# A change to a kernel

A Trainium2 kernel in Tile. Each change is traced through the code before it is run; then its result is given, and at the end why.

## The inputs

From the reference program:

~~~python
D_MODEL = 1024
BATCH = 1
SEQ = 1024
DEPTH = 2
N_META = 16
D_MIX = 1024
FOURIER_HEADS = 4
FOURIER_HEAD_DIM = 64
D_FOURIER = FOURIER_HEADS * FOURIER_HEAD_DIM
POOL_WINDOWS = (2, 4, 8, 16)
N_POOL_GROUPS = 4
POOL_GROUP_DIM = 64
D_POOL = N_POOL_GROUPS * POOL_GROUP_DIM
MLA_HEADS = 4
QK_NOPE_DIM = 128
QK_ROPE_DIM = 64
V_HEAD_DIM = 128
D_ATTN = MLA_HEADS * V_HEAD_DIM
Q_LORA_RANK = 384
KV_LORA_RANK = 256
ROPE_THETA = 10000.0
QUERY_BLOCK = 128
NORM_EPS = 1e-6
IN_SIZES = (D_FOURIER, D_FOURIER, D_POOL, D_POOL, Q_LORA_RANK, KV_LORA_RANK, QK_ROPE_DIM, D_ATTN)
D_IN = 2 * D_FOURIER + 2 * D_POOL + Q_LORA_RANK + KV_LORA_RANK + QK_ROPE_DIM + D_ATTN
DEPTH_2 = 1
PLE_DIM = 256
N_BRANCHES = 4
BRANCH_WIDTH = D_MODEL // 4
HEAD_DIM = 64
N_HEADS = BRANCH_WIDTH // HEAD_DIM
S5_GROUP_CH = 16
S5_GROUPS = BRANCH_WIDTH // S5_GROUP_CH
S5_STATE = 64
RWKV_DECAY_LORA = 64
RWKV_AAA_LORA = 64
RWKV_GATE_LORA = 128
D_FF = 4 * D_MODEL
QBLOCK = 128
LN_EPS = 1e-5
def setup_inputs(seed=0):
    out = dict(first_inputs(seed))
    for name, value in second_inputs(seed + 1).items():
        if name != "x":
            out[name + "_2"] = value
    return out
def setup_inputs(seed=0):
    import zlib
    import numpy as np
    out = dict(_drawn_inputs(seed))
    spreads = {}
    factors = {'q_norm_w': 3.501, 'kv_norm_w': 2.747}
    for name, (base, spread) in spreads.items():
        noise = np.random.default_rng([zlib.crc32(name.encode()), seed]).standard_normal(out[name].shape)
        drawn = base * np.exp(spread * noise) if base else spread * noise
        out[name] = __import__('jax').numpy.asarray(drawn.astype(out[name].dtype))
    for name, factor in factors.items():
        out[name] = (out[name] * factor).astype(out[name].dtype)
    return out
~~~

## The kernel

This version passes the check below. Parts that the changes do not touch are left out, as marked.

~~~python
import math
from contextlib import ExitStack, contextmanager
import numpy as np
import concourse.bacc as bacc
import concourse.bass as bass
import concourse.tile as tile
from concourse import bass_utils, mybir
from concourse.masks import make_identity
from concourse._compat import with_exitstack
F32 = mybir.dt.float32
F32R = mybir.dt.float32r
AF = mybir.ActivationFunctionType
# ... lines 13 to 16 left out
P = 128
NM = 16
L1 = 1040
LP = 1044
CH = 348
W = 1048
NCHUNK = [(0, 348), (348, 348), (696, 348)]
TCHUNK = [(0, 512), (512, 512)]
# ... lines 25 to 27 left out
ALPHA = 2.0**0.25
MLP_CHUNKS = (5, 5, 5, 5, 6, 6)
LAST_CHUNKS = [(0, 512), (512, 256), (768, 256)]
NSLOT = 29
NTEMP = 11
NWEIGHT = 6
NLOAD = 2
class Core:
    def __init__(self, ctx, tc):
        self.tc = tc
        self.nc = tc.nc
        self.pool = ctx.enter_context(tc.tile_pool(name="slots", bufs=NSLOT))
        self.cp = ctx.enter_context(tc.tile_pool(name="consts", bufs=1))
# ... lines 41 to 47 stand in the diff
        self.ones = self.cp.tile([P, P], F32, name="ones")
        nc.vector.memset(self.ones, 1.0)
        self.eps = {}
        for v in (1e-6, 1e-5, 64e-5, 0.0):
            self.eps[v] = self.cp.tile([P, 1], F32, name=self.nm("eps"))
            nc.vector.memset(self.eps[v], v)
    @contextmanager
    def phase(self, name):
        old = self.cp
        with self.tc.tile_pool(name=name, bufs=1) as self.cp:
            yield
        self.cp = old
# ... lines 60 to 62 left out
    def slot(self, s, dt=F32):
        return self.pool.tile([P, W], dt, tag="s", name=self.nm(s), bufs=NSLOT)
    def temp(self, s, dt=F32):
        return self.pool.tile([P, W], dt, tag="t", name=self.nm(s), bufs=NTEMP)
    def side(self, s, dt=F32):
        return self.pool.tile([P, W], dt, tag="l", name=self.nm(s), bufs=NLOAD)
    def bank(self, s):
        return self.psum.tile([P, 512], F32, tag="b", name=self.nm(s), bufs=8)
    def load(self, s, ap):
        t = self.side(s)
        self.nc.sync.dma_start(out=t[:, : ap.shape[-1]], in_=ap)
        return t
    def feed(self, us):
        self.debt += us
        while self.filler is not None and self.debt > 0:
            t = next(self.filler, None)
            if t is None:
# ... lines 80 to 89 stand in the diff
        nc.vector.tensor_tensor(lo, src, hi.bitcast(F32), ALU.subtract)
    def split_new(self, s, src, n, new=None):
        new = new or self.slot
        hi = new(s + "h", F32R)
        lo = new(s + "l", F32R)
        self.split(hi[:, :n], lo[:, :n], src[:, :n])
        return hi, lo
    def weight(self, s, ap):
        part, k, m = ap.shape
        n = k * m
# ... lines 100 to 106 stand in the diff
        )
    def mm3(self, out, a, b, start, stop):
        mm = self.nc.tensor.matmul
        mm(out, a[0], b[0], start=start, stop=False)
        mm(out, a[0], b[1], start=False, stop=False)
        mm(out, a[1], b[0], start=False, stop=stop)
    def proj(self, w, x, chunks, evac, off=0):
        wh, wl = w
        for c, (lo, n) in enumerate(chunks):
            o = self.bank("pj")[: wh.shape[2], :n]
            t = slice(off + lo, off + lo + n)
            for k, (xh, xl) in enumerate(x):
                self.mm3(o, (wh[:, k, :], wl[:, k, :]), (xh[:, t], xl[:, t]), k == 0, k == len(x) - 1)
            evac(c, lo, n, o)
    def proj_side_by_side(self, ws, x, chunks, evacs, off=0, before=None):
        outs = [[self.bank("pj")[: w[0].shape[2], :n] for _, n in chunks] for w in ws]
        for k in range(len(x)):
            xh, xl = x[k]
            for (wh, wl), out in zip(ws, outs):
                for o, (lo, n) in zip(out, chunks):
                    t = slice(off + lo, off + lo + n)
                    self.mm3(o, (wh[:, k, :], wl[:, k, :]), (xh[:, t], xl[:, t]), k == 0, k == len(x) - 1)
        if before is not None:
            before()
        for out, evac in zip(outs, evacs):
            for c, (lo, n) in enumerate(chunks):
                evac(c, lo, n, out[c])
    def squares(self, tiles, n, off=0):
        nc = self.nc
        acc = None
        for t in tiles:
            sq = self.temp("sq")
            nc.scalar.activation(sq[:, :n], t[:, off : off + n], AF.Square)
            if acc is None:
                acc = sq
            else:
                nc.vector.tensor_tensor(acc[:, :n], acc[:, :n], sq[:, :n], ALU.add)
        return acc
    def inv_root(self, dst, acc, n, d, eps, floor=None, heads=None):
        nc = self.nc
        e = 1 if heads is None else 2
        m = P if n % P == 0 else KT
        nt = n // m
        r = self.cp.tile([P, 2 * 9], F32, tag="ir", name=self.nm("ir"), bufs=2)
        ps = self.bank("ms")
        for j in range(nt):
            rhs = self.ones[:, 0:1] if heads is None else heads
            nc.tensor.matmul(ps[:m, j * e : (j + 1) * e], acc[:, j * m : (j + 1) * m], rhs, start=True, stop=True)
        nc.scalar.activation(r[:m, : nt * e], ps[:m, : nt * e], AF.Sqrt, bias=self.eps[eps][:m], scale=1.0 / d)
        if floor is not None:
            nc.vector.tensor_scalar(r[:m, : nt * e], r[:m, : nt * e], floor, None, ALU.max)
        nc.vector.reciprocal(r[:m, : nt * e], r[:m, : nt * e])
        if heads is not None:
# ... lines 160 to 163 left out
        for j0 in range(0, nt, per):
            ps = self.bank("mb")
            k = min(per, nt - j0)
            for j in range(j0, j0 + k):
                o = ps[:, (j - j0) * m : (j - j0 + 1) * m]
                lhs = r[:m, j : j + 1].to_broadcast([m, P]) if heads is None else dst[:, j * P : (j + 1) * P]
                nc.tensor.matmul(o, lhs, self.ident[:m, :m], start=True, stop=True)
            nc.scalar.copy(dst[:, j0 * m : j0 * m + k * m], ps[:, : k * m])
class Fourier:
    def __init__(self, c, a, l):
# ... lines 174 to 178 left out
        self.cw = c.cp.tile([P, 512], F32, name=c.nm("fcw"), tag="fcw")
        for t in range(2):
# ... lines 181 to 189 left out
            nc.scalar.copy(self.cw[:, t * 256 : (t + 1) * 256], ps[:, :256])
        self.folds = []
    def fold(self, x):
# ... lines 193 to 197 left out
        nc.vector.tensor_tensor(m_[:, 1:520], x[:, 1:520], x[:, 1039:520:-1], ALU.subtract)
# ... lines 199 to 201 left out
        for i, (src, op) in enumerate(((p_, ALU.add), (m_, ALU.subtract), (p_, ALU.subtract), (m_, ALU.add))):
# ... lines 203 to 207 left out
        self.folds.append(f)
    def finish(self, gate):
        c, nc, a = self.c, self.c.nc, self.a
        y = [c.temp("fy") for t in range(2)]
        for par in range(2):
# ... lines 213 to 216 left out
            for n in range(3):
                tb = c.temp("ftb", F32R)
                nc.gpsimd.dma_start(out=tb[:87, :1048], in_=a["fourier_tab"][par, n])
                tabs.append(tb)
            for n in range(3):
# ... lines 222 to 231 left out
                c.split(z[n][0][:87], z[n][1][:87], ps[:87])
            for t in range(2):
# ... lines 234 to 245 left out
                b = c.cp.tile([P, 262], F32, name=c.nm("fb"), tag="fb", bufs=1)
                nc.scalar.copy(b, pab[1][:, :262])
                pa = pab[0]
                yt = y[t]
                if par == 0:
                    nc.vector.tensor_tensor(yt[:, 0:521:2], pa[:, 0:261], b[:, 0:261], ALU.subtract)
                    nc.vector.tensor_tensor(yt[:, 1038:520:-2], pa[:, 1:260], b[:, 1:260], ALU.add)
                else:
                    nc.vector.tensor_tensor(yt[:, 1:520:2], pa[:, 0:260], b[:, 0:260], ALU.subtract)
# ... lines 255 to 258 left out
def pool_prep(c, t, x, pconst):
    nc = c.nc
    xp, s, s2 = c.temp("pxp"), c.temp("ps"), c.temp("ps2")
    if t == 0:
# ... lines 263 to 265 left out
        nc.scalar.copy(xp[:, pad : pad + L1], x[:, :L1])
# ... lines 267 to 290 left out
    nc.vector.scalar_tensor_tensor(
# ... lines 292 to 296 left out
        ALU.subtract,
    )
    for q, (u, v) in enumerate(((0, 8), (L1 - 8, L1))):
        k = t * 17 + q * 8
        nc.vector.tensor_tensor(y[:, u:v], s2[:, off + u : off + v], pconst[:, k : k + 8], ALU.mult)
        nc.vector.tensor_tensor(y[:, u:v], y[:, u:v], x[:, u:v], ALU.subtract)
    return y
def pool_finish(c, a, l, ys, gate, pscale):
    nc = c.nc
    w = c.weight("pw", a["pool_w"][l])
    for t in range(2):
        x = c.split_new("py", ys[t], LP, c.temp)
        g = gate[t]
        def evac(i, lo, n, ps, g=g, t=t):
            nc.vector.scalar_tensor_tensor(
                g[:, lo : lo + n], ps, pscale[:, t : t + 1], g[:, lo : lo + n], ALU.mult, ALU.mult
            )
        c.proj((w[0][:, t : t + 1, :], w[1][:, t : t + 1, :]), [x], NCHUNK, evac)
# ... lines 315 to 321 left out
class Mla:
    SCALE = (128 + 64) ** -0.5
    def __init__(self, c, a, l, last):
        self.c, self.a, self.l = c, a, l
        if last:
# ... lines 327 to 337 left out
    def prepare_keys(self, ckv, kr, kvw):
        c = self.c
        self.kvn = [c.split_new("kn", t, LP) for t in self.normed(ckv, kvw, 256)]
        tab = (c.load("cos", self.a["rope_cos"]), c.load("sin", self.a["rope_sin"]))
        kro = c.temp("kro")
        rope(c, kro, kr, LP, tab)
        self.kr = c.split_new("kr", kro, LP)
    def prepare_queries(self, cq, qw):
        c = self.c
        self.qn = [c.split_new("qn", t, LP, c.temp) for t in self.normed(cq, qw, 384)]
        self.tab = (c.load("cos", self.a["rope_cos"]), c.load("sin", self.a["rope_sin"]))
    def queries(self):
# ... lines 350 to 352 left out
        def rotary(pr):
            wq = c.weight("wqr", a["w_q"][l, 4 + pr])
# ... lines 355 to 357 left out
            c.proj(wq, self.qn, NCHUNK, evac_qr)
            qro = c.temp("qro")
            rope(c, qro, qr, LP, self.tab)
            for e in range(2):
                q2 = c.slot("q2", F32R)
                me, ot = (slice(0, 64), slice(64, 128)) if e == 0 else (slice(64, 128), slice(0, 64))
                nc.scalar.copy(q2[me, :LP], qro[me, :LP])
                nc.vector.tensor_tensor(q2[ot, :LP], qro[me, :LP], q2[me, :LP].bitcast(F32), ALU.subtract)
                self.qrope[2 * pr + e] = (q2, me)
        def plain(h):
            wq = c.weight("wq", a["w_q"][l, h])
            qh, ql = c.slot("qh", F32R), c.slot("ql", F32R)
            def evac_q(i, lo, n, ps):
                nc.scalar.activation(qh[:, lo : lo + n], ps, AF.Copy, scale=scale)
                nc.vector.scalar_tensor_tensor(
                    ql[:, lo : lo + n], ps, scale, qh[:, lo : lo + n].bitcast(F32), ALU.mult, ALU.subtract
                )
            c.proj(wq, self.qn, NCHUNK, evac_q)
# ... lines 376 to 381 left out
    def values(self, pr, vt):
        c, l = self.c, self.l
        wv = c.weight("wv", self.a["w_v"][l, pr])
        s = [c.slot("v", F32R) for _ in range(5)]
        for kt in range(9):
# ... lines 387 to 396 left out
            c.split(hi, lo, ps[:KT, :256])
            vt.append((hi, lo))
            yield
    def keys(self, h, out):
        c = self.c
        wk = c.weight("wk", self.a["w_k"][self.l, h])
        new = c.slot if h % 2 == 0 else c.side
        kh, kl = new("kh", F32R), new("kl", F32R)
        out[h] = (kh, kl)
        for lo, n in NCHUNK:
# ... lines 407 to 411 left out
            c.split(kh[:, t], kl[:, t], ps[:, :n])
            yield
    def scores(self, h, k, q0, n, tiles):
# ... lines 415 to 417 left out
        mx = c.cp.tile([P, 8], F32, name=c.nm("mx"), tag="mx", bufs=12)
        parts = []
        for x, (lo, m) in enumerate(NCHUNK):
# ... lines 421 to 426 left out
            nc.vector.tensor_reduce(mx[:n, x : x + 1], o, AX.X, ALU.max)
            parts.append((ks, o))
            if x == 2:
                nc.vector.tensor_reduce(mx[:n, 3:4], mx[:n, 0:3], AX.X, ALU.max, negate=True)
                p = c.temp("p")
                nc.vector.memset(p[:n, L1:LP], 0.0)
                for x, (ks, o) in enumerate(parts):
                    nc.scalar.activation(p[:n, ks], o, AF.Exp, bias=mx[:n, 3:4], accum_out=mx[:n, 4 + x : 5 + x])
                nc.vector.tensor_reduce(mx[:n, 7:8], mx[:n, 4:7], AX.X, ALU.add)
                nc.vector.reciprocal(mx[:n, 7:8], mx[:n, 7:8])
                tiles.append((p, mx))
            yield
    def output(self, h, vt, grp, tiles, gate):
# ... lines 440 to 445 left out
        ps = c.bank("rb")
        x = 0
        for (_, n), (p, mx) in zip(grp, tiles):
            nc.tensor.matmul(ps[:, x : x + n], mx[:n, 7:8].to_broadcast([n, P]), c.ident[:n, :n], start=True, stop=True)
            x += n
        nc.vector.tensor_tensor(gate[:, g0 : g0 + gn], ps[:, :gn], gate[:, g0 : g0 + gn], ALU.mult)
        yield
        po = None
        def transposes(b):
# ... lines 455 to 460 left out
            for kt in kts:
                for (q0, n), (p, mx) in zip(grp, tiles):
# ... lines 463 to 465 left out
            c.split(hi[:KT, o : o + x], lo[:KT, o : o + x], pt[:KT, :x])
# ... lines 467 to 475 left out
        for b in range(nb + d):
            if b < nb:
                transposes(b)
            if b >= d:
                if po is None:
# ... lines 481 to 484 left out
            yield
    def attend(self, gate, late):
# ... lines 487 to 494 left out
        slot = 0
        credit = 0.0
        for h in range(4):
            for gi, grp in enumerate(self.groups):
                side = []
                if gi == len(self.groups) - 1 and h < 3:
                    side.append(self.keys(h + 1, ks))
                if (h, gi) == (2, 0):
                    side.append(self.values(1, vts[1]))
                if h == 3:
                    side.append(late(gi))
# ... lines 506 to 508 left out
                for q0, n in grp:
                    for _ in self.scores(h, ks[h], q0, n, tiles):
                        slot += 1
                        while waiting and waiting[0][0] <= slot:
                            work.append(waiting.pop(0)[1])
                        credit = min(credit + rate, 3.0) if work else 0.0
                        while work and credit >= 1.0:
                            if next(work[0], 0) == 0:
# ... lines 517 to 519 left out
                        for _ in range(2 if (h, gi) == (2, 0) else 1):
                            if side and next(side[0], 0) == 0:
                                side.pop(0)
                waiting.append((slot + lag, self.output(h, vts[h // 2], grp, tiles, gate[h])))
                for s in side:
# ... lines 525 to 529 left out
def first_half(c, a, vec, pconst):
# ... lines 531 to 533 left out
    for l in range(2):
        last = l == 1
# ... lines 536 to 538 left out
        hx = []
        acc = None
        def normed_part(t, k, w, n, hx):
            nonlocal acc
            hi, lo = c.slot("hh", F32R), c.slot("hl", F32R)
            nc.scalar.activation(hi[:, :n], t[:, :n], AF.Copy, scale=w[:, k : k + 1])
            nc.vector.scalar_tensor_tensor(
                lo[:, :n], t[:, :n], w[:, k : k + 1], hi[:, :n].bitcast(F32), ALU.mult, ALU.subtract
            )
            hx.append((hi, lo))
            square(t, n)
        def square(t, n):
            nonlocal acc
            sq = c.temp("sq")
            nc.scalar.activation(sq[:, :n], t[:, :n], AF.Square)
            if acc is None:
                acc = sq
            else:
                nc.vector.tensor_tensor(acc[:, :n], acc[:, :n], sq[:, :n], ALU.add)
        ws = []
        if l == 0:
            for k in range(8):
                t = c.slot("h")
                nc.sync.dma_start(out=t[:, :LP], in_=src[k])
                if k in (0, 2):
                    ws.append(c.weight("wi", a["w_in"][l, 7 + k // 2]))
                normed_part(t, k, nw, LP, hx)
            del t
        else:
            hx = h_new
            acc = h_acc
            ws = [c.weight("wi", a["w_in"][l, 7 + f]) for f in range(2)]
        r = c.cp.tile([P, LP], F32, name=c.nm("r"), tag="r", bufs=1)
        def project(f, silu=False, w=None):
            w = w or c.weight("wi", a["w_in"][l, f])
            t = c.slot("u")
            def evac(i, lo, n, ps):
                nc.vector.tensor_tensor(t[:, lo : lo + n], ps, r[:, lo : lo + n], ALU.mult)
                if silu:
                    nc.scalar.activation(t[:, lo : lo + n], t[:, lo : lo + n], AF.Silu)
            if w in ws:
                return t, evac
            c.proj(w, hx, NCHUNK, evac)
            return t
        at = Mla(c, a, l, last)
        mspill = c.dr.tile([4, P, LP], F32, name=f"mspill{l}")
        first = [project(7 + f, w=ws[f]) for f in range(2)]
        c.proj_side_by_side(
            ws, hx, NCHUNK, [e for _, e in first], before=lambda: c.inv_root(r, acc, LP, 1024, 1e-6)
# ... lines 588 to 590 left out
        ws = []
# ... lines 592 to 598 left out
        py = [pool_prep(c, t, project(2 + t), pconst) for t in range(2)]
# ... lines 600 to 602 left out
        pg = [project(12 + f, True) for f in range(2)]
# ... lines 604 to 612 left out
        lo0, n0, chunks = (0, LP, NCHUNK) if not last else (NM, 1024, TCHUNK)
        mx = [None] * 8
# ... lines 615 to 627 left out
        acc = None
        nxt = vec[:, 8:16]
        spill = c.dr.tile([8, P, LP], F32, name=f"spill{l}") if not last else None
        for f in range(8):
# ... lines 632 to 634 left out
            def evac(i, lo, n, ps):
                nc.vector.tensor_tensor(n_[:, lo : lo + n], ps, t[:, lo0 + lo : lo0 + lo + n], ALU.add)
# ... lines 637 to 663 left out
class Heads:
    def __init__(self, c, project, wv, h, fox, consts, f_bias=None):
# ... lines 666 to 669 left out
        ws = [c.weight(name + "v", wv[i][:, :, :nv]) for i in range(2)]
# ... lines 671 to 737 left out
    def scores(self, qk, h, i, tiles):
# ... lines 739 to 742 left out
        parts = []
        if self.fox:
            mx = c.cp.tile([P, 6], F32, name=c.nm("mx"), tag="mx", bufs=14)
        for x, lo in enumerate(range(0, n, 512)):
# ... lines 747 to 883 left out
class Rwkv:
# ... lines 885 to 892 left out
    def shifted(self, f, j, new):
# ... lines 894 to 896 left out
        def evac(i, lo, n, ps):
            nc.scalar.copy(t[:, 1 + lo : 1 + lo + n], ps)
        self.project(f, evac)
        nc.vector.tensor_tensor(d[:, :1024], t[:, 0:1024], t[:, 1:1025], ALU.subtract)
# ... lines 901 to 904 left out
    def headsum(self, src, evac):
        c, nc = self.c, self.c.nc
        for lo in (0, 512):
            ps = c.bank("hs")
            nc.tensor.matmul(ps, self.k["bd64"], src[:, lo : lo + 512], start=True, stop=True)
            evac(slice(lo, lo + 512), ps)
    def prepare(self, p):
        c, nc, vec = self.c, self.c.nc, self.vec
        col = lambda n: vec[n][:, p : p + 1]
        T = slice(0, 1024)
        k = self.shifted(8 + p, 2 + p, c.temp)
        cs, al = c.temp("cs"), c.temp("al")
        for lo in (0, 512):
# ... lines 918 to 920 left out
            nc.scalar.activation(cs[:, t], ps, AF.Sigmoid, bias=col("w0"))
            ps = c.bank("la")
            nc.tensor.matmul(ps, self.wa2[64:128, p * P : p * P + P], self.wa[64:128, t], start=True, stop=True)
            nc.scalar.activation(al[:, t], ps, AF.Sigmoid, bias=col("a0"))
        sq, rn = c.temp("sq"), c.temp("rn")
        nc.scalar.activation(sq[:, T], k[:, T], AF.Square, scale=col("k_k"))
        r = self.shifted(6 + p, p, c.temp)
        c.inv_root(rn, sq, 1024, 1, 0.0, 1e-12, self.heads)
# ... lines 929 to 933 left out
        self.lam = c.cp.tile([P, 16], F32, name=c.nm("lam"), tag="lam", bufs=2)
        nc.vector.tensor_copy(self.lam, e1[:, 64:1025:64])
        kk = sq
# ... lines 937 to 992 left out
    def half(self, p, i, z, y):
# ... lines 994 to 1021 left out
        c.feed(2)
# ... lines 1023 to 1035 left out
        tokens(lambda b: self.v[:, t0 + b * P : t0 + (b + 1) * P], lambda ps: nc.scalar.copy(vb[:, 0:512], ps))
        tokens(lambda b: bk[:, b * P : (b + 1) * P], lambda ps: nc.scalar.copy(vb[:, 512:1024], ps))
        tokens(lambda b: bk[:, 512 + b * P : 512 + (b + 1) * P], lambda ps: nc.scalar.copy(kb[:, 0:512], ps))
        def to_rhs(ps):
            v = ps.rearrange("p (b e k) -> p b e k", b=4, e=2)
            for e in range(2):
                nc.scalar.copy(m4(rhs, P)[:, :, e, he[e]], v[:, :, e, :])
        tokens(lambda b: a4[:, b, 0, :], to_rhs)
        V = lambda b, e: vb[:, b * P + e * 64 : b * P + e * 64 + 64]
        ps = c.bank("kv")
# ... lines 1046 to 1050 left out
        for e in range(2):
            nc.scalar.copy(m4(rhs, P)[:, :, e, he[1 - e]], v[:, :, e, :])
        n16, n32, xt, w = c.temp("n16"), c.temp("n32"), c.temp("xt"), c.temp("w")
        q4 = lambda x: x.rearrange("p (m t) -> p m t", m=4)
        def by4(mm, evac):
            for g in range(2):
# ... lines 1057 to 1060 left out
                evac(slice(g * 512, g * 512 + 512), ps)
            c.feed(1)
# ... lines 1063 to 1066 left out
        add = lambda x: lambda t, ps: nc.vector.tensor_tensor(x[:, t], ps, x[:, t], ALU.add)
        cpy = lambda x: lambda t, ps: nc.scalar.copy(x[:, t], ps)
        by4(lambda o, s: nc.tensor.transpose(o, ut[:, s], c.ident), lower)
        c.feed(22)
# ... lines 1071 to 1082 left out
        pr, py = c.bank("pr"), c.bank("py")
# ... lines 1084 to 1092 left out
        nc.scalar.copy(ry[:, 512:1024], py)
        gt = c.slot("gt")
        c.feed(1)
# ... lines 1096 to 1109 left out
        py = c.bank("py")
        for j in range(8):
            c.feed(0.7)
            b, par = j // 2, j % 2
            ps = c.bank("z")
            for e in range(2):
# ... lines 1116 to 1121 left out
                nc.tensor.matmul(o, kb[rows, f], vb[rows, f], start=False, stop=z is None)
            nz = c.cp.tile([P, 64], F32, name=c.nm("z"), tag="z", bufs=4)
            if z is None:
# ... lines 1125 to 1134 left out
            first = z is None
# ... lines 1136 to 1141 left out
    def norm(self, p, y):
        c, nc, vec = self.c, self.c.nc, self.vec
        T = slice(0, 1024)
        col = lambda n: vec[n][:, p : p + 1]
        m, sq = c.temp("gm"), c.temp("gs")
        self.headsum(y, lambda t, ps: nc.vector.scalar_tensor_tensor(y[:, t], ps, -1.0 / 64, y[:, t], ALU.mult, ALU.add))
        nc.scalar.activation(sq[:, T], y[:, T], AF.Square)
        c.feed(2)
        c.inv_root(m, sq, 1024, 64, 64e-5, heads=self.heads)
        c.feed(1)
        nc.vector.scalar_tensor_tensor(y[:, T], y[:, T], col("lnx_g"), m[:, T], ALU.mult, ALU.mult)
        nc.vector.scalar_tensor_tensor(y[:, T], y[:, T], col("lnx_b"), self.bonus[:, T], ALU.add, ALU.add)
        for lo in (0, 512):
# ... lines 1155 to 1158 left out
    def run(self, out):
        c, nc = self.c, self.c.nc
        self.heads = c.cp.tile([P, 2], F32, name="heads")
# ... lines 1162 to 1167 left out
        for p in range(2):
            self.prepare(p)
            if p == 0:
                self.g1 = self.shifted(13, 7, c.slot)
                nc.scalar.activation(self.g1[:, :1024], self.g1[:, :1024], AF.Sigmoid)
            y = c.slot("yr")
            z = None
            for i in range(2):
                k = 2 * p + i
                self.dgather = c.dr.tile([8, 8, 16, 16], F32, name=f"dg{k}")
                self.dscatter = c.dr.tile([8, 8, 16, 16], F32, name=f"ds{k}")
                z = self.half(p, i, z, y)
            self.norm(p, y)
            out(p, y)
class S5:
    T = 128
    def __init__(self, c, a, project, consts):
# ... lines 1185 to 1187 left out
        for s in range(2):
            t = c.slot("su")
            project(s, lambda i, lo, n, ps: nc.scalar.copy(t[:, lo : lo + n], ps))
            self.u.append(t)
        self.parameters()
    def parameters(self):
# ... lines 1194 to 1196 left out
        par = c.cp.tile([P, 24], F32, name="s5par", tag="s5par", bufs=1)
        nc.sync.dma_start(out=par, in_=a["s5_par"])
        lre, lim, ldt = (par[:, 8 * i : 8 * i + 8] for i in range(3))
        sm = c.cp.tile([P, 128], F32, name="s5sm", tag="s5sm", bufs=1)
        w = iter(sm[:, 8 * i : 8 * i + 8] for i in range(16))
        dt, mag, ang, k, si, co = (next(w) for _ in range(6))
# ... lines 1203 to 1208 left out
        for part in TURN:
            v.scalar_tensor_tensor(ang, k, -part, ang, ALU.mult, ALU.add)
# ... lines 1211 to 1215 left out
        nr, li, den, t1, fre, fim = (next(w) for _ in range(6))
# ... lines 1217 to 1229 left out
        TT(fim, fim, t1, ALU.subtract)
# ... lines 1231 to 1236 left out
        nc.scalar.copy(cc[:, 0:256], bc[:, 512:768])
# ... lines 1238 to 1244 left out
        TT(o[0], o[0], o[2], ALU.subtract)
# ... lines 1246 to 1249 left out
        ps = c.bank("s5t")
        for x in range(4):
            nc.tensor.transpose(ps[:, x * P : (x + 1) * P], bb[:, x * P : (x + 1) * P], c.ident)
        for r in range(2):
            g.memset(self.bz[r][:, :1024], 0.0)
            for s in range(2):
                for j in range(4):
                    rows = slice(32 * j, 32 * j + 32)
                    nc.scalar.copy(
                        self.bz[r][rows, (4 * s + j) * P : (4 * s + j + 1) * P], ps[rows, (2 * r + s) * P : (2 * r + s + 1) * P]
                    )
        T = self.T
# ... lines 1262 to 1268 left out
        while n < T:
# ... lines 1270 to 1273 left out
            TT(C[:, :, hi], C[:, :, hi], X[:, :, th], ALU.subtract)
# ... lines 1275 to 1281 left out
    def chain(self, s, y, dcol):
        c, nc = self.c, self.c.nc
        v, g = nc.vector, nc.gpsimd
        T = self.T
# ... lines 1286 to 1302 left out
        yield
        for k in range(n):
# ... lines 1305 to 1312 left out
            g.tensor_tensor(im, im, t1, ALU.subtract)
            yield
            if k + 1 < n:
                bu = inputs(k + 1)
            for i, x in enumerate((re, im)):
                if carry is not None:
                    v.tensor_tensor(x[:, 0:512:T], x[:, 0:512:T], carry[:, 4 * i : 4 * i + 4], ALU.add)
                v.tensor_tensor_scan(x, self.M[:, half], x, 0.0, ALU.mult, ALU.add)
            yield
# ... lines 1322 to 1327 left out
            yield
            v.tensor_tensor(xr, xr, t0, ALU.subtract)
            v.tensor_tensor(xi, xi, t1, ALU.add)
            if k + 1 < n:
                carry = c.cp.tile([P, 8], F32, name=c.nm("scar"), tag="scar", bufs=4)
# ... lines 1333 to 1350 left out
            yield
    def run(self, y, dcol):
        chains = [self.chain(s, y, dcol) for s in range(2)]
        for _ in range(3):
            next(chains[0])
        while chains:
            for g in list(chains):
                if next(g, 0) == 0:
                    chains.remove(g)
                self.c.feed(1.1)
    def gate(self, y, bcol):
        c, nc = self.c, self.c.nc
        for s in range(2):
            nc.scalar.activation(y[s][:, :1024], y[s][:, :1024], AF.Gelu_apprx_tanh)
        yx = [c.split_new("yg", y[s], 1024, c.temp) for s in range(2)]
        for s in range(2):
            w = c.weight("glu", self.a["s5_glu"][s])
            sg = c.temp("sg")
            def evac(i, lo, n, ps):
                t = slice(lo, lo + n)
# ... lines 1371 to 1383 stand in the diff
    w = weight(0)
    for f in range(32):
        ps = [c.bank("fg") for _ in TCHUNK]
        for part in range(2):
            now = w
            if (f, part) != (31, 1):
                w = weight(2 * f + part + 1)
            for o, (lo, n) in zip(ps, TCHUNK):
                for j in range(4):
# ... lines 1393 to 1403 stand in the diff
    hx = [c.split_new("x", x2[k], 1024) for k in range(8)]
    del x2[:]
# ... lines 1406 to 1418 stand in the diff
            y = [c.slot("ys") for _ in range(2)]
            s5 = S5(c, a, project, None)
            s5.run(y, vec2["s5_d"])
            s5.gate(y, vec2["s5_b"])
            for p in range(2):
                keep(0)(p, y[p])
            del s5, y
        with c.phase("heads"):
            k = attn_consts(c, a)
            for n, fox in ((1, True), (3, False)):
                y = [c.slot("yh") for _ in range(2)]
                Heads(c, project, a["w_fv" if fox else "w_sv"], hx, fox, k, vec2["fox"]).attend(y, 0.7)
# ... lines 1431 to 1467 stand in the diff
    def along(norm, steps):
        if norm is not None:
            for _ in range(steps):
                next(norm, None)
    hs = [c.temp("r1") for f in range(8)]
    norm = None
    for chunk in TCHUNK:
        for f in range(8):
            t = hs[f]
            def evac(i, lo, m, ps):
                o = slice(lo, lo + m)
                for j in range(2):
                    nc.vector.scalar_tensor_tensor(
                        t[:, o], hx[f][j][:, o].bitcast(F32), ALPHA, ps if j == 0 else t[:, o], ALU.mult, ALU.add
                    )
            c.proj(c.weight("wo2", a["w_out_2"][f]), mx, [chunk], evac)
            along(norm, 2)
        def done(f, o):
            c.split(hx[f][0][:, o], hx[f][1][:, o], hs[f][:, o])
        norm = layer_norm(c, hs, vec2["ln1_g"], vec2["ln1_b"], *chunk, done)
    del mx
    px = []
# ... lines 1490 to 1518 stand in the diff
        for f in range(f0, f0 + size):
            hi, lo_ = c.slot("gh", F32R), c.slot("gl", F32R)
            def evac(i, lo, m, ps):
                o = slice(lo, lo + m)
                b = c.temp("ge")
                r, q = b[:, 0:m], b[:, 512 : 512 + m]
                nc.scalar.activation(r, ps, AF.Relu)
                nc.vector.tensor_tensor(q, ps, r, ALU.mult)
                c.split(hi[:, o], lo_[:, o], q)
            c.proj(c.weight("m1", a["mlp_w1"][f]), hx, TCHUNK, evac)
            gx.append((hi, lo_))
# ... lines 1530 to 1542 stand in the diff
                def done(f, o):
                    nc.sync.dma_start(out=out[f][:, o], in_=hs[f][:, o])
                norm = layer_norm(c, hs, vec2["ln2_g"], vec2["ln2_b"], *chunks[0], done)
        f0 = f1
    along(norm, 99)
def layer_norm(c, ts, g, b, lo, n, done):
    nc = c.nc
    t = slice(lo, lo + n)
    nb = n // P
    u, v = c.temp("ln"), c.slot("ln")
    acc, bufs = u[:, :n], [u[:, 512 : 512 + n], v[:, :n], v[:, 512 : 512 + n]]
    st = c.cp.tile([P, 8], F32, name=c.nm("st"), tag="st", bufs=2)
    def sums(dst, func, scale, bias=0.0):
        ps = c.bank("ls")
        for j in range(nb):
            nc.tensor.matmul(ps[:, j : j + 1], acc[:, j * P : (j + 1) * P], c.ones[:, 0:1], start=True, stop=True)
        nc.scalar.activation(dst, ps[:, :nb], func, scale=scale, bias=bias)
    def spread(src):
        ps = c.bank("lb")
        for j in range(nb):
            nc.tensor.matmul(
                ps[:, j * P : (j + 1) * P], src[:, j : j + 1].to_broadcast([P, P]), c.ident, start=True, stop=True
            )
        return ps[:, :n]
    for f in range(1, 8):
        nc.gpsimd.tensor_tensor(acc, ts[0][:, t] if f == 1 else acc, ts[f][:, t], ALU.add)
    yield
    sums(st[:, :nb], AF.Copy, -1.0 / 1024)
    yield
    m = spread(st)
    for f in range(8):
        nc.vector.tensor_tensor(ts[f][:, t], ts[f][:, t], m, ALU.add)
# ... lines 1575 to 1581 stand in the diff
    nc.vector.reciprocal(st[:, 4 : 4 + nb], st[:, 4 : 4 + nb])
    yield
    r = spread(st[:, 4:8])
    for f in range(8):
        x = ts[f][:, t]
        nc.vector.scalar_tensor_tensor(x, x, g[:, f : f + 1], r, ALU.mult, ALU.mult)
        nc.scalar.activation(x, x, AF.Identity, bias=b[:, f : f + 1])
        done(f, t)
        if f % 2 == 1:
            yield
def _cols(v):
    return np.ascontiguousarray(np.asarray(v).reshape(-1, P).T)
def _wtiles(w, groups):
# ... lines 1595 to 1597 left out
    for g in groups:
        out.append(w[:, g].reshape(k, P, len(g)).transpose(1, 0, 2))
# ... lines 1600 to 1613 left out
    hi = np.ldexp(np.rint(m * 4096) / 4096, e)
# ... lines 1615 to 1626 left out
    hi, lo = _round12(tab)
# ... lines 1628 to 1662 left out
):
# ... lines 1664 to 1670 left out
    cols.append(np.concatenate([krc, krc]))
    cols += [ar(i, i + P) for i in (256, 384, 768, 896, 1728, 1856, 1984, 2112)]
    qc = [ar(h * 192, h * 192 + 128) for h in range(4)]
    for p in range(2):
        qc.append(np.concatenate([(2 * p + e) * 192 + 128 + ROPE_PERM for e in range(2)]))
# ... lines 1676 to 1752 left out
def second_layout(w):
# ... lines 1754 to 1762 left out
    return {
        "w_in_2": _wtiles(w["w_in"], [ar(s, s + P) for s in starts]),
# ... lines 1765 to 1768 left out
        "w_branch": np.stack([_wfours(w["w_branch"][n], oc) for n in range(4)]),
        "w_out_2": _wtiles(w["w_out"], oc),
        "ple_gate": _wtiles(w["ple_gate_w"], oc),
        "ple_w": _wfours(w["ple_w"], oc),
        "p": np.ascontiguousarray(w["p"][0].T).reshape(2, P, 1024),
        "mlp_w1": _wtiles(w["mlp_w1"], fc),
        "mlp_w2": _wtiles(w["mlp_w2"], oc),
# ... lines 1776 to 1778 left out
def load_vec2(c, ap):
    t = c.cp.tile([P, sum(VEC2_COLS) + 1], F32, name="vec2")
# ... lines 1781 to 1787 left out
IN_NAMES = (
    "x vec w_in fourier_w pool_w w_q w_k w_v w_out fourier_tab fourier_cs rope_cos rope_sin pool_const "
    "w_in_2 w_fv w_sv rwkv_lora vec2 w_branch w_out_2 ple_gate ple_w p mlp_w1 mlp_w2 s5_par s5_bc s5_glu "
    "attn_const rwkv_const"
).split()
@with_exitstack
def tile_network(ctx: ExitStack, tc: tile.TileContext, *aps):
# ... lines 1795 to 1798 left out
    with c.phase("mixing"):
        vec = c.cp.tile([P, 38], F32, name="vec")
        nc.sync.dma_start(out=vec, in_=a["vec"])
        pconst = c.cp.tile([P, 34], F32, name="pconst")
# ... lines 1803 to 1805 left out
def kernel(**inputs):
    first = {k: v for k, v in inputs.items() if not k.endswith("_2")}
    second = {k[:-2]: v for k, v in inputs.items() if k.endswith("_2")}
    host = {**first_layout(**first), **second_layout(second)}
    nc = bacc.Bacc("TRN2", target_bir_lowering=False, num_devices=1)
    arrays, args = {}, []
    for name in IN_NAMES:
        v = np.ascontiguousarray(host[name])
        arrays[f"in_{name}_dram"] = v
        args.append(nc.dram_tensor(f"in_{name}_dram", v.shape, mybir.dt.from_np(v.dtype), kind="ExternalInput").ap())
    args.append(nc.dram_tensor("out_0_dram", (8, P, 1024), F32, kind="ExternalOutput").ap())
# ... lines 1817 to 1821 left out
~~~

## The check

Each version is built for the chip and then run in the instruction-level simulator with its race detector on. The run must end, and the outputs must be finite and agree with the reference within bounds. A version can fail by a data race, a semaphore race, a deadlock, NaN or inf, wrong values, a read of memory that it has not written, or a refusal by the build. The simulator fills memory that was never written with NaN and refuses most reads of bytes that still belong to an earlier tile. Tile gives a tile its slot at its first write; tiles of one tag take their slots in the order in which the code first writes them, while other ready work may be reordered; a deadlock over slots is found when the kernel is built.

## Change 1, to the kernel above

~~~diff
--- before.py
+++ after.py
@@ -41,7 +41,7 @@
         self.psum = ctx.enter_context(tc.tile_pool(name="banks", bufs=8, space=PSUM))
         self.dr = ctx.enter_context(tc.tile_pool(name="spill", bufs=1, space=DRAM))
         self.n = 0
-        self.filler, self.debt = None, 0.0
+        self.filler, self.debt, self.left = None, 0.0, 0.0
         nc = self.nc
         self.ident = self.cp.tile([P, P], F32, name="ident")
         make_identity(nc, self.ident)
@@ -80,10 +80,11 @@
                 self.filler = None
             else:
                 self.debt -= t
+                self.left -= t
         if self.filler is None:
             self.debt = 0.0
-    def drain(self):
-        self.feed(1e9)
+    def drain(self, parts=1):
+        self.feed(self.left / parts + (1e-3 if parts == 1 else 0.0))
     def split(self, hi, lo, src):
         nc = self.nc
         nc.scalar.copy(hi, src)
@@ -100,7 +101,8 @@
         new = lambda x, dt: self.pool.tile([P, 1040], dt, tag="w", name=self.nm(x), bufs=NWEIGHT)
         raw, hi, lo = new(s, F32), new(s + "h", F32R), new(s + "l", F32R)
         self.nc.sync.dma_start(out=raw[:part, :n].rearrange("p (k m) -> p k m", k=k), in_=ap)
-        self.split(hi[:part, :n], lo[:part, :n], raw[:part, :n])
+        self.nc.scalar.copy(hi[:part, :n], raw[:part, :n])
+        self.nc.gpsimd.tensor_tensor(lo[:part, :n], raw[:part, :n], hi[:part, :n].bitcast(F32), ALU.subtract)
         return (
             hi[:part, :n].rearrange("p (k m) -> p k m", k=k),
             lo[:part, :n].rearrange("p (k m) -> p k m", k=k),
@@ -1371,13 +1373,17 @@
                 nc.scalar.activation(sg[:, t], ps, AF.Sigmoid, bias=bcol[:, s : s + 1])
             c.proj(w, yx, TCHUNK, evac)
             nc.vector.tensor_tensor(y[s][:, :1024], y[s][:, :1024], sg[:, :1024], ALU.mult)
+GATE_ORDER = (0, 2, 1, 3)
+GATE_STEP = 0.65
 def gate_filler(c, a, hx, gd, pool):
     nc = c.nc
+    def tile_of(f):
+        return GATE_ORDER[f // 8] * 8 + f % 8
     def weight(u):
         raw = pool.tile([P, 512], F32, tag="fr", name=c.nm("fr"), bufs=2)
         t = c.side("fw", F32R)
         nc.sync.dma_start(
-            out=raw.rearrange("p (k m) -> p k m", k=4), in_=a["w_in_2"][18 + u // 2][:, 4 * (u % 2) : 4 * (u % 2) + 4, :]
+            out=raw.rearrange("p (k m) -> p k m", k=4), in_=a["w_in_2"][18 + tile_of(u // 2)][:, 4 * (u % 2) : 4 * (u % 2) + 4, :]
         )
         c.split(t[:, 0:512], t[:, 512:1024], raw)
         return t
@@ -1393,11 +1399,11 @@
                     k = 4 * part + j
                     wh, wl = now[:, j * P : (j + 1) * P], now[:, 512 + j * P : 512 + (j + 1) * P]
                     c.mm3(o, (wh, wl), [x[:, lo : lo + n] for x in hx[k]], k == 0, k == 7)
-                    yield 0.65
+                    yield GATE_STEP
         for o, (lo, n) in zip(ps, TCHUNK):
             s = pool.tile([P, 512], F32, tag="fg", name=c.nm("fg"), bufs=1)
             nc.scalar.activation(s, o, AF.Sigmoid)
-            nc.sync.dma_start(out=gd[f // 8, f % 8][:, lo : lo + n], in_=s)
+            nc.sync.dma_start(out=gd[tile_of(f)][:, lo : lo + n], in_=s)
 def second_half(c, a, x2, vec2, out):
     nc = c.nc
     T = slice(0, 1024)
@@ -1406,13 +1412,13 @@
     def project(f, evac):
         c.proj(c.weight("w2", a["w_in_2"][f]), hx, TCHUNK, evac)
     yd = c.dr.tile([4, 2, P, 1024], F32, name="branches")
-    gd = c.dr.tile([4, 8, P, 1024], F32, name="gates")
+    gd = c.dr.tile([32, P, 1024], F32, name="gates")
     def keep(n):
         def put(p, y):
             nc.sync.dma_start(out=yd[n, p], in_=y[:, T])
         return put
     with c.phase("branches"):
-        c.filler = gate_filler(c, a, hx, gd, c.cp)
+        c.filler, c.left = gate_filler(c, a, hx, gd, c.cp), 32 * 16 * GATE_STEP
         with c.phase("rwkv"):
             Rwkv(c, a, project, vec2, rwkv_consts(c, a)).run(keep(2))
         with c.phase("s5"):
@@ -1431,37 +1437,40 @@
                 for p in range(2):
                     keep(n)(p, y[p])
                 del y
-        c.drain()
-    merged, mx = [None] * 8, []
-    order = (0, 2, 1, 3)
-    for n in order:
-        last = n == order[-1]
-        yx = []
-        for p in range(2):
-            t = c.load("yb", yd[n, p])
-            yx.append(c.split_new("yb", t, 1024))
-        for f in range(8):
-            s = c.side("gs") if last else c.slot("gs")
-            nc.sync.dma_start(out=s[:, T], in_=gd[n, f])
-            first = merged[f] is None
-            if first:
-                merged[f] = c.temp("mg")
-            m = merged[f]
-            t = m if first else c.temp("mt")
-            def evac(i, lo, w, ps):
-                o = slice(lo, lo + w)
-                nc.vector.tensor_tensor(t[:, o], ps, s[:, o], ALU.mult)
-                if not first:
-                    (nc.vector if last else nc.gpsimd).tensor_tensor(m[:, o], m[:, o], t[:, o], ALU.add)
-            if f % 4 == 0:
-                w = c.weight("wb", a["w_branch"][n, f // 4])
-            k = slice(f % 4 * 2, f % 4 * 2 + 2)
-            c.proj([x[:, k, :] for x in w], yx, TCHUNK, evac)
-            if last and f < 4:
-                mx.append(c.split_new("mg", m, 1024))
-                merged[f] = None
-        del s, t, m
-    del yx
+        merged, mx = [None] * 8, []
+        for n in GATE_ORDER:
+            last = n == GATE_ORDER[-1]
+            yx = []
+            for p in range(2):
+                t = c.slot("yb")
+                nc.sync.dma_start(out=t[:, T], in_=yd[n, p])
+                yx.append(c.split_new("yb", t, 1024))
+            for f in range(8):
+                if last:
+                    c.drain()
+                else:
+                    c.drain(24 - GATE_ORDER.index(n) * 8 - f)
+                s = c.side("gs") if last else c.slot("gs")
+                nc.sync.dma_start(out=s[:, T], in_=gd[n * 8 + f])
+                first = merged[f] is None
+                if first:
+                    merged[f] = c.temp("mg")
+                m = merged[f]
+                t = m if first else c.temp("mt")
+                def evac(i, lo, w, ps):
+                    o = slice(lo, lo + w)
+                    nc.vector.tensor_tensor(t[:, o], ps, s[:, o], ALU.mult)
+                    if not first:
+                        (nc.vector if last and i else nc.gpsimd).tensor_tensor(m[:, o], m[:, o], t[:, o], ALU.add)
+                if f % 4 == 0:
+                    w = c.weight("wb", a["w_branch"][n, f // 4])
+                k = slice(f % 4 * 2, f % 4 * 2 + 2)
+                c.proj([x[:, k, :] for x in w], yx, TCHUNK, evac)
+                if last and f < 4:
+                    mx.append(c.split_new("mg", m, 1024))
+                    merged[f] = None
+            del s, t, m
+        del yx
     for k, new in ((4, c.slot), (5, c.slot), (6, c.temp), (7, c.side)):
         mx.append(c.split_new("mg", merged[k], 1024, new))
         merged[k] = None
@@ -1490,29 +1499,40 @@
     for k in range(2):
         t = c.load("p", a["p"][k])
         px.append(c.split_new("p", t, 1024))
+    def gated(f, chunk):
+        s = c.slot("pg")
+        lo, m = chunk
+        c.proj(
+            c.weight("wpg", a["ple_gate"][f]),
+            hx,
+            [chunk],
+            lambda i, lo, m, ps: nc.scalar.activation(s[:, 0:m], ps, AF.Sigmoid),
+        )
+        yield
+        t = hs[f][:, lo : lo + m]
+        def evac(i, lo, m, ps):
+            nc.vector.tensor_tensor(s[:, 0:m], ps, s[:, 0:m], ALU.mult)
+            nc.vector.scalar_tensor_tensor(t, t, ALPHA, s[:, 0:m], ALU.mult, ALU.add)
+        if f % 4 == 0:
+            wp[:] = c.weight("wp", a["ple_w"][f // 4])
+        k = slice(f % 4 * 2, f % 4 * 2 + 2)
+        c.proj([x[:, k, :] for x in wp], px, [chunk], evac)
+        yield
+    wp = []
+    before = iter(())
     for chunk in TCHUNK:
         for f in range(8):
-            s = c.slot("pg")
-            c.proj(
-                c.weight("wpg", a["ple_gate"][f]),
-                hx,
-                [chunk],
-                lambda i, lo, m, ps: nc.scalar.activation(s[:, 0:m], ps, AF.Sigmoid),
-            )
+            now = gated(f, chunk)
+            next(now)
             along(norm, 1)
-            def evac(i, lo, m, ps):
-                o = slice(lo, lo + m)
-                t = hs[f]
-                nc.vector.tensor_tensor(s[:, 0:m], ps, s[:, 0:m], ALU.mult)
-                nc.vector.scalar_tensor_tensor(t[:, o], t[:, o], ALPHA, s[:, 0:m], ALU.mult, ALU.add)
-            if f % 4 == 0:
-                w = c.weight("wp", a["ple_w"][f // 4])
-            k = slice(f % 4 * 2, f % 4 * 2 + 2)
-            c.proj([x[:, k, :] for x in w], px, [chunk], evac)
+            next(before, None)
             along(norm, 1)
-        along(norm, 99)
-        norm = None
-    del px, s, w
+            before = now
+        if norm is not None:
+            along(norm, 99)
+            norm = None
+    next(before)
+    del px, wp, before, now
     f0 = 0
     for size in MLP_CHUNKS:
         gx = []
@@ -1530,13 +1550,22 @@
         f1 = f0 + size
         if f1 == 32:
             del hx
+            ws = []
+            for f in range(8):
+                raw, hi, lo_ = c.side("m2"), c.slot("m2h", F32R), c.slot("m2l", F32R)
+                n = size * P
+                nc.sync.dma_start(out=raw[:, :n].rearrange("p (k m) -> p k m", k=size), in_=a["mlp_w2"][f][:, f0:f1, :])
+                c.split(hi[:, :n], lo_[:, :n], raw[:, :n])
+                ws.append([x[:, :n].rearrange("p (k m) -> p k m", k=size) for x in (hi, lo_)])
+            del raw, hi, lo_
         for chunks in [TCHUNK] if f1 < 32 else [[x] for x in LAST_CHUNKS]:
             for f in range(8):
                 t = hs[f]
                 def evac(i, lo, m, ps):
                     o = slice(lo, lo + m)
                     nc.vector.tensor_tensor(t[:, o], ps, t[:, o], ALU.add)
-                c.proj(c.weight("m2", a["mlp_w2"][f][:, f0:f1, :]), gx, chunks, evac)
+                w = ws[f] if f1 == 32 else c.weight("m2", a["mlp_w2"][f][:, f0:f1, :])
+                c.proj(w, gx, chunks, evac)
                 along(norm, 2)
             if f1 == 32:
                 along(norm, 99)
@@ -1575,7 +1604,7 @@
         sq = bufs[f % 3] if f else acc
         nc.scalar.activation(sq, ts[f][:, t], AF.Square)
         if f:
-            nc.vector.tensor_tensor(acc, acc, sq, ALU.add)
+            (nc.vector if f % 2 else nc.gpsimd).tensor_tensor(acc, acc, sq, ALU.add)
         if f % 2 == 1:
             yield
     sums(st[:, 4 : 4 + nb], AF.Sqrt, 1.0 / 1024, c.eps[1e-5])
~~~

### Trace

1. Hunks in order.
 - `__init__`: adds `left`.
 - `feed`: `self.left -= t`. `drain(parts)` feeds `left / parts`, plus 1e-3 when parts is 1.
 - `weight`: the low half moves to GpSimd (tag `w`, 6 slots).
 - `gate_filler`: gate tiles are reordered by `tile_of`, and `gd` becomes 32 tiles.
 - Merge: moves into the `branches` phase. `yb` uses tag `s`, and drains are interleaved.
 - PLE: becomes the generator `gated`. `wp` holds the `ple_w` weights, and the old `del px, s, w` becomes `del px, wp, before, now`.
 - MLP end: eight pairs `m2h`/`m2l` in tag `s`, raw in tag `l`.
 - `layer_norm`: alternate adds move to GpSimd.

2. `weight`: is the GpSimd subtract legal? `raw`, `hi` and `lo` come from `self.pool`, which is SBUF. The PSUM rule in the Trainium skill (PSUM — Partial Sum Buffer) forbids GpSimd only PSUM operands. The `layer_norm` operands `acc` and `sq` are slices of `u` and `v`, also SBUF. The merge add uses `m` and `t`, which are temps; `ps` is read only by `nc.vector`. All three are legal.

3. Gate indices. `tile_of(8)` = 2*8+0 = 16, and `tile_of(31)` = 31. The merge reads `gd[n * 8 + f]`: for n=2, f=0 that is 16, the ninth tile produced. Names match. Is a tile produced before it is read? With R steps left of 512 at the start, the read at position j comes after about 512 - R*(23-j)/24 steps, against 16(j+1)+1 needed. At j=0 this asks R below about 517, and at j=23 it gives 512 against 385. The first three branches close.

4. The end of the filler. The last `yield GATE_STEP` is number 512; the Sigmoid and the store of `gd[31]` come after it, so a 513th `next` is needed. `feed` loops only while `self.debt > 0`. Let the debt before a parts=1 drain be d, at most 0, because each feed stops only at or below zero while the filler lives. The drain makes the debt d + left + 0.001. After all remaining yields the debt is d + 0.001 and `left` is 0. Each further drain adds 0.001. Parts=1 occurs once at n=1, f=7 (24-16-7=1) and eight times for the last branch, so the 513th `next` happens only if d is above about -0.009. Since d can lie anywhere down to -0.65, a filler still alive at the merge is likely to stay unfinished, leaving `gd[31]` unwritten. Whether it is still alive depends on feeds in lines left out, so this is possible, not certain.

5. Slots of tag `s` in the merge: `hx` 16, `yx` 4, a transient `yb`, then at most two `gs`. In the last branch `gs` is in tag `l` and `mx` grows to 8: 16+4+8 = 28 of 29. After `del yx`, two more pairs give 16+8+4 = 28. Temps: eight `mg` plus two `mt` make 10 of 11. This closes.

6. PLE dataflow. Does `wp` change under an earlier `gated`? Order for f=4: part one of 4, then part two of 3, which reads the old `wp`. Part two of 4 runs a trip later and loads the next one. Each generator has its own `s` and `t`, so binding is sound. The deferred f=7 of chunk 0 touches only columns 0 to 511 of `hs`, while the norm works on 512 to 1023. The values are right.

7. Tag `w` in the PLE, with `NWEIGHT = 6`. Who holds weights? The merge in `second_half` ran `w = c.weight("wb", a["w_branch"][n, f // 4])`, binding the function's local `w` to views of a `hi` and a `lo`. `evac(i, lo, w, ps)` has its own parameter and does not rebind it. The merge ends with `del s, t, m` and `del yx`; `w` is not deleted. The `wo2` loop passes its weight inline and does not rebind `w`.

8. Did the previous version also hold it? There `w = c.weight("wp", ...)` in the PLE replaced the stale pair and `del px, s, w` dropped it. At most 2 held + 3 new = 5 slots. Now `wp` is a separate list, and the next assignment to `w` is `w = ws[f] if f1 == 32 else ...` in the MLP.

9. Trips by hand, counting held `w` slots.
 - f=0, part one: stale `w` 2 + `wpg` raw, hi, lo 3 = 5; the three go on return.
 - f=1, part one: 5 again. Then part two of f=0 loads `wp`: 2+3 = 5, leaving stale 2 + `wp` 2 = 4.
 - f=2, part one: `wpg` needs raw, hi and lo, 4+3 = 7 of 6. Raw takes the fifth and hi the sixth. `lo` needs a slot at its first write, `tensor_tensor(lo, raw, hi, SUBTRACT)`.

10. Can any of the six be freed? Raw is released only after its accessors, and the subtract that writes `lo` is one of them. Hi is needed by this subtract and by the matmuls. `wp` is still used by f=1 to f=3, whose second parts come after this load. The stale `w` is held by name until the MLP. Does a name keep a slot? `weight` returns only views and the tiles' own names end there, yet `proj` uses them later, so the views keep them; the deletions throughout the code (`del s, t, m`, `merged[f] = None`) serve the same lifetime. Nothing frees a slot, and reordering ready work does not help, since `lo` is what raw waits on. This is a cycle over slots.

11. MLP end: 12 slots of `gx` + 16 of `ws` + 1 of `layer_norm` = 29 of 29, provided `del hx` frees 16. An unfinished filler from step 4 would still hold `hx` as its argument, and then 16+12 = 28 leaves one slot for sixteen tiles: a second deadlock over slots, conditional on step 4.

12. Weighing. Step 9 does not depend on the feeds and is met when slots are assigned, before any simulated read of `gd[31]`. The possible fault of step 4 leads at the build to the same kind of failure (step 11), and only otherwise to an unwritten read. The forecast is a deadlock over the six weight slots in the PLE, found at the build.

Verdict before the run: it deadlocks (chance of passing: 7 in 100).

### Result

The version produced NaN or inf.

~~~text
NonfiniteError: gates_11083 has 131072 nan elements, 100%
~~~

## Trying a fix

Step 4's fault: 131072 is 128 by 1024, one whole `gates` tile, and 100% means neither half was stored, as step 4 expects of `gd[31]`; the message prints no index. `drain`'s 1e-3 must give way to a feed that surely exhausts the filler.

~~~diff
--- before.py
+++ after.py
@@ -85,5 +85,5 @@
             self.debt = 0.0
     def drain(self, parts=1):
-        self.feed(self.left / parts + (1e-3 if parts == 1 else 0.0))
+        self.feed(self.left / parts if parts > 1 else 1e9)
     def split(self, hi, lo, src):
         nc = self.nc
~~~

With parts 1, the debt stays positive until the generator ends, so the 513th `next` writes both halves of `gd[31]` before the last branch reads any gate; the shared drains are unchanged. Added are two Sigmoids and two stores, with the pool still open. The completed build speaks against the deadlocks of steps 9 and 11, and ending the filler holds nothing longer. Wrong values or a race in later code, which the NaN could hide, remain the risk. Chance of passing: 86 in 100.

The patched version passed the check.

The pass bears out that the filler had stopped short. The patched version was not run on a chip. The patch cures the fault: the first `parts == 1` drain, at n=1, f=7, now runs the generator to its end, and the last branch's drains find nothing left. It gives up nothing of the change, since the shared drains still spread the gate work over the first three branches, and no other printed place needs mending.

## Why change 1 failed

The rule comes from the code: whatever a generator does after its last `yield` needs one more `next`, and `left` counts only yields. A budget that spends `left` exactly therefore stops before the last tile's Sigmoids and stores, unless the debt carries it over. Before the change, `self.feed(1e9)` ran the generator to its end ahead of every gate load.

A chip would be harmed too: the store is never issued, so the load takes whatever the DRAM held.

The trace in hindsight. Step 4 worked out the cause but left it "possible, not certain"; only the small window of d, or an early end of the filler, escapes it. Step 3's count holds for the first three branches; its "+1" is the `next` after a tile's last yield, and the last branch is left to step 4.

Step 10 went wrong: "so the views keep them" made a stale Python name hold a slot, with no line for that. Step 10 itself ties a release to a tile's accessors, and `weight` drops its own tile names on return. The stale `w` has no later access. The patched version keeps that `w` and the same PLE loop and still builds, so the cycle concluded in steps 9 and 10 is false, and the two stale slots that step 9 counts are very likely not held. Step 8's comparison, in which rebinding and `del` free the pair, rests on the same premise.

Step 11's extra deadlock did not come either: the failing version reached the simulator with an unfinished filler that still referred to `hx`. How Tile releases those slots was not run separately. Step 12 then ranked the deadlock that never came above the real fault.

To carry over. When an exhaustive drain of a generator is replaced by a budget, count the `next` needed after its last `yield` and carry the debt's sign through; a reader must depend on the store having been emitted. Do not charge a slot to a Python name without a line that says names hold slots.
